# A change to a kernel

A Trainium2 kernel in Tile for eight cores. Each change is traced through the code before it is run; then its result is given, and at the end why.

## The inputs

From the reference program:

~~~python
D_MODEL = 1024
BATCH = 1
SEQ = 256
DEPTH = 2
GRID_W = 64
CTX_LEN = 256
N_BRANCH = 4
BRANCH_W = 256
ML_HEADS = 4
ML_DH = 64
ML_CHUNK = 128
CONV_W = 3
DA_HEADS = 4
DA_DK = 32
DA_DV = 64
Q_BLOCK = 128
ROPE_BASE = 10000.0
FN_GROUPS = 4
FN_GD = 64
SG_GROUPS = 4
SG_GD = 64
SG_CHUNK = 128
D_FF = 2816
EPS = 1e-6
COL_SIZES = (2 * ML_HEADS * ML_DH, ML_HEADS * ML_DH, ML_HEADS * ML_DH, 4 * ML_HEADS,
             2 * DA_HEADS * DA_DK, 2 * DA_HEADS * DA_DK, DA_HEADS * DA_DV,
             FN_GROUPS * FN_GD, SG_GROUPS * SG_GD, SG_GROUPS * SG_GD, N_BRANCH * D_MODEL)
IN_WIDTH = sum(COL_SIZES)
kernel_name = 'hybrid_mlstm_diffattn_fnet_sgu_dit_trunk'
_first_inputs = setup_float32
_narrow_inputs = setup_float32
~~~

The reference program's inputs, by name, type and shape, before any split over the cores:

~~~text
x: bfloat16 [1, 256, 1024]
c: bfloat16 [1, 1024]
ctx: bfloat16 [1, 256, 1024]
c_ctx: bfloat16 [1024]
w_ada: bfloat16 [2, 1024, 6144]
b_ada: bfloat16 [2, 6144]
norm_g: bfloat16 [2, 4, 1024]
w_in: bfloat16 [2, 1024, 6672]
ml_conv_w: bfloat16 [2, 3, 512]
ml_conv_b: bfloat16 [2, 512]
ml_gate_b: bfloat16 [2, 2, 2, 4]
ml_norm: bfloat16 [2, 256]
da_lam: bfloat16 [2, 4, 32]
da_subln: bfloat16 [2, 64]
sg_norm: bfloat16 [2, 256]
sg_w: bfloat16 [2, 4, 128, 128]
sg_b: bfloat16 [2, 4, 128]
w_branch: bfloat16 [2, 4, 256, 1024]
w_out: bfloat16 [2, 1024, 1024]
ffn_up: bfloat16 [2, 1024, 5632]
ffn_conv_w: bfloat16 [2, 3, 2816]
ffn_conv_b: bfloat16 [2, 2816]
ffn_down: bfloat16 [2, 2816, 1024]
~~~

## The kernel

This version passes the check below. Parts that the changes do not touch are left out, as marked.

~~~python
import math
import ml_dtypes
import numpy as np
import concourse.bass as bass
from concourse import mybir
G = [list(range(8))]
A = mybir.AluOpType
F = mybir.ActivationFunctionType
BF = mybir.dt.bfloat16
F32 = mybir.dt.float32
C8 = ("core_a", "core_b", "hbm")
C4 = ("core_a", "core_b")
EPS = 1e-6
# ... lines 14 to 32 left out
def _constants():
# ... lines 34 to 82 left out
    for half in range(2):
        k = half * 128 + np.arange(128)
        for b in range(2):
# ... lines 86 to 90 left out
            tp = k[None, :]
# ... lines 92 to 96 left out
class Sched:
# ... lines 98 to 103 left out
    def bank(self, key, shape, dtype=F32):
        self.banks[key] = (shape, dtype)
    def op(self, name, eng, dur, fn, deps=(), ready=0.0, uses=(), lat=0.0, tail=0.0, boost=0.0):
        assert name not in self.ops, name
        for d in deps:
            assert d in self.ops, (name, d)
        self.ops[name] = dict(name=name, eng=eng, dur=dur, fn=fn, deps=list(deps), ready=ready, uses=list(uses),
                              lat=lat, tail=tail, boost=boost, idx=len(self.ops))
    def xfer(self, name, dur, deps, **kw):
        self.op(name, "DQ", dur, lambda: None, deps, lat=0.9, **kw)
# ... lines 114 to 184 left out
class Pre:
    def __init__(self, S, p):
        self.S, self.p = S, p
    def n(self, k):
        return k[1:] if k[0] == "/" else self.p + k
    def bank(self, key, shape, dtype=F32):
        self.S.bank(self.n(key), shape, dtype)
    def op(self, name, eng, dur, fn, deps=(), ready=0.0, uses=(), lat=0.0, tail=0.0):
        self.S.op(self.n(name), eng, dur, fn, [self.n(d) for d in deps], ready, [self.n(k) for k in uses], lat, tail)
    def xfer(self, name, dur, deps, **kw):
        self.S.xfer(self.n(name), dur, [self.n(d) for d in deps], **kw)
# ... lines 196 to 202 left out
class Boost:
    def __init__(self, S):
        self.S = S.S if isinstance(S, Boost) else S
    def op(self, *a, **k):
        self.S.op(*a, **k, boost=6.0)
    def __getattr__(self, k):
        return getattr(self.S, k)
    def __getitem__(self, k):
        return self.S[k]
class Net:
    def __init__(self, tc, ins, outs, pools):
        self.tc, self.nc, self.ins, self.outs = tc, tc.nc, ins, outs
        self.per, self.wk, self.ps = pools
# ... lines 216 to 258 left out
        nc, per = self.nc, self.per
# ... lines 260 to 267 left out
        self.ident = self.cb[:, 0, :]
        self.mats = self.cb[:, 6:12, :]
        self.wl = [dict(), dict()]
        self.xraw = per.tile([128, 2, 256], BF, name="xraw")
        self.loads_(self.cb[:, 0:2, :], dr["cb"][:, 0:2, :])
        for st, nm in ((0, "ctx"), (1, "x")):
# ... lines 274 to 281 left out
    def load_small(self):
        ins, sm, h64 = self.ins, self.smrows, self.h * 64
# ... lines 284 to 291 left out
        per, ins, dr = self.per, self.ins, self.dr
# ... lines 293 to 298 left out
        per, dr = self.per, self.dr
# ... lines 300 to 306 left out
    def load_ada(self, l, after=None, depth=None):
        w = self.per.tile([128, 8, 768], BF, name="wada", tag="wada")
        src = self.ins["w_ada"][l].rearrange("(k p) f -> p k f", p=128)
# ... lines 310 to 316 left out
        per = self.per
# ... lines 318 to 320 left out
    def row_ops(self, S, ready):
        nc, per = self.nc, self.per
# ... lines 323 to 327 left out
        def r1():
            nc.vector.tensor_tensor(lt[:], la[:, :, :, 0, :], la[:, :, :, 1, :], A.mult)
            nc.vector.tensor_reduce(ls[:], lt[:].rearrange("p l a c -> p (l a) c"), mybir.AxisListType.X, A.add)
        def r2():
# ... lines 332 to 346 left out
    def fixed(self):
        nc, per = self.nc, self.per
        self.nhalf = per.tile([128, 8], F32, name="nhalf")
        nc.vector.memset(self.nhalf[:], -0.5)
        self.epsb = per.tile([128, 2], F32, name="epsb")
        nc.vector.memset(self.epsb[:, 0:1], EPS)
        nc.vector.memset(self.epsb[:, 1:2], 4.0 * EPS)
        self.pair = per.tile([128, 128], F32, name="pairf")
# ... lines 355 to 358 left out
        self.xo = [None, None]
# ... lines 360 to 376 left out
    def load_mixer(self, l, after=None):
        per, ins = self.per, self.ins
# ... lines 379 to 392 left out
        self.wl[l].update(fm=fm, tm=tm, ow=ow, wsr=wsr)
# ... lines 394 to 406 left out
    def load_fm(self, l, after=None):
# ... lines 408 to 411 left out
    def load_ow(self, l, after=None):
# ... lines 413 to 418 left out
    def load_gates(self, l, after=None):
        per, ins = self.per, self.ins
# ... lines 421 to 430 left out
        self.wl[l].update(wg=wg, wb=wb)
    def load_wout(self, l, after=None):
        wo = self.per.tile([128, 8, 1024], BF, name="wout", tag="wout")
        src = self.ins["w_out"][l].rearrange("(k p) f -> p k f", p=128)
# ... lines 435 to 437 left out
    def load_up(self, l, after=None):
        up = self.per.tile([128, 8, 704], BF, name="wup", tag="wup")
        src = self.ins["ffn_up"][l].rearrange("(k p) f -> p k f", p=128)
# ... lines 441 to 446 left out
    def load_dn(self, l, after=None):
# ... lines 448 to 452 left out
    def start_ops(self, S, hraw, hT):
        nc, per = self.nc, self.per
        op, bank = S.op, S.bank
# ... lines 456 to 459 left out
        op("s.pair", "DVE", 0.1, lambda: nc.vector.tensor_copy(self.pair[:], self.cb[:, 1, :]), (), 3.0)
        cv = self.cv
        op("s.rowc", "PE", 0.1, lambda: nc.tensor.transpose(S["s.rowc"][:], self.rowc[:], self.ident[0:16, 0:16]), (), 4.2, ["s.rowc"])
        op("s.cv", "DVE", 0.1, lambda: nc.vector.tensor_copy(cv[:], S["s.rowc"][:]), ["s.rowc"], 0, ["s.rowc"])
        op("s.rowb", "PE", 0.1, lambda: nc.tensor.transpose(S["s.rowb"][:], self.rowb[:], self.ident[0:12, 0:12]), (), 7.3, ["s.rowb"])
        op("s.bv", "DVE", 0.1, lambda: nc.vector.tensor_copy(self.bv[:], S["s.rowb"][:]), ["s.rowb"], 0, ["s.rowb"])
        op("s.rows", "PE", 0.1, lambda: nc.tensor.transpose(S["s.rows"][:], self.rows[:], self.ident[0:64, 0:64]), (), 10.2, ["s.rows"])
        op("s.vec", "DVE", 0.1, lambda: nc.vector.tensor_copy(vec[:], S["s.rows"][:]), ["s.rows"], 0, ["s.rows"])
        ng = per.tile([128, 16], F32, name="cng")
        sc = per.tile([128, 16], F32, name="csc")
        op("s.ng", "DVE", 0.1, lambda: nc.vector.tensor_scalar(ng[:], cv[:], -1.0, 80.0, A.mult, A.min), ["s.cv"])
# ... lines 471 to 477 left out
        mod = per.tile([128, 8, 12], F32, name="mod0")
        self.coll(S, "s.c", lambda: [hraw[:, 0], hraw[:, 1], mod[:]], 3, [])
        xs = []
        for st in (0, 1):
            def cpy(st=st):
                self.xo[st] = per.tile([128, 256], F32, name="xo%d" % st, tag="xo%d" % st, bufs=2)
# ... lines 484 to 487 left out
            xn = self.lz([128, 256], BF, name="xn%d" % st)
            hs = self.lz([128, 8, 32], BF, name="hs%d" % st)
            bank(t + "pt", [128, 2, 128], BF)
            op(t + "xn", "DVE", 0.27, lambda st=st, r=r, xn=xn: nc.vector.tensor_scalar(xn[:], self.xo[st][:], r[:], None, A.mult), [t + "r"])
            def tp(xn=xn, t=t):
                for j in range(2):
                    nc.tensor.transpose(S[t + "pt"][:, j, :], xn[:, j * 128:(j + 1) * 128], self.ident)
# ... lines 495 to 497 left out
            def send(st=st, hs=hs, t=t):
# ... lines 499 to 509 left out
        for k in range(8):
            def mm(k=k):
                for b in range(6):
                    nc.tensor.matmul(S["s.pm"][:, b, :], lhsT=W["ada"][:, k, b * 128:(b + 1) * 128], rhs=self.sct[:, k, :],
                                     start=(k == 0 and b == 0), stop=(k == 7), skip_group_check=True)
            op("s.mm%d" % k, "PE", 0.17, mm, prev, (5.4, 6.0, 7.3, 8.4)[k // 2], ["s.pm"])
            prev = ["s.mm%d" % k]
        op("s.sn", "DVE", 0.1, lambda: nc.vector.tensor_tensor(
            snd[:], S["s.pm"][:], self.bv[:, 0:6].unsqueeze(2).to_broadcast([128, 6, 2]), A.add), prev + ["s.bv"], 0, ["s.pm"], boost=9.0)
# ... lines 519 to 527 left out
        rb = per.tile([128, 2, 2, 256], BF, name="modB0")
# ... lines 529 to 535 left out
        hd = []
        for st in (0, 1):
# ... lines 538 to 550 left out
        for st in (0, 1):
# ... lines 552 to 561 left out
        sm = self.smrows
# ... lines 563 to 578 left out
    def warm(self, S, name, n, deps, ready=0.0):
# ... lines 580 to 582 left out
            S.op("%s.%d" % (name, i), "PE", 0.107, lambda: self.nc.tensor.matmul(
                S[name][:], lhsT=self.ident, rhs=self.cb[:, 0, :], start=True, stop=True), prev, ready, [name], boost=-50.0)
# ... lines 585 to 591 left out
    def mixer_ops(self, S, l, hT, R, hd):
# ... lines 593 to 597 left out
        ident = self.ident
        op, bank = S.op, S.bank
# ... lines 600 to 609 left out
        def chain(name, key, out, pairs, n, cols, parts, ready=0.0, deps=()):
# ... lines 611 to 624 left out
        for st in (0, 1):
# ... lines 626 to 632 left out
            def gins(st=st, key=key):
                g = S[key][:, :, 192:208].rearrange("p b (d w h) -> p b d w h", d=2, w=2)
                for d in range(2):
                    src = g[:, :, d, :, bass.ds(h, 1)].rearrange("p b w o -> p b (w o)")
                    if d == 1:
                        src = src[:, ::-1, :]
# ... lines 639 to 643 left out
        def f(w):
            return gin[:].rearrange("p d q w -> p (d q) w")[:, :, w]
        ab = self.lz([128, 8], F32, name="gab")
        ex = self.lz([128, 8], F32, name="gex")
        ln = self.lz([128, 8], F32, name="gln")
        lc = self.lz([128, 2, 8], F32, name="glc")
        hl = self.lz([128, 2, 2, 8], BF, name="ghl")
# ... lines 651 to 674 left out
        def pr():
# ... lines 676 to 701 left out
            op("mo%d" % d, "DVE", 0.13, lambda d=d: nc.vector.tensor_copy(mo[:, d, lo:2, :], m_own(d, lo, 2)), ["mr"])
        hTo = self.lz([128, 2, 8, 128], BF, name="hTo")
        for st in own:
            op("hTo%d" % st, "DVE", 0.34, lambda st=st: nc.vector.tensor_copy(hTo[:, st], hT[:, st, :, bass.ds(s * 128, 128)]), hdep(st), hr(st))
        if l == 0:
            self.row_ops(S, R["dft"] + 1.5)
        r3, r4, r2 = (["r3"], ["r4"], ["r2"]) if l == 0 else ([], [], [])
# ... lines 709 to 714 left out
        for st in (0, 1):
            prev = [chain("pq%d" % st, "pq%d" % st, lambda st=st: S["pq%d" % st][:], lambda k, st=st: (W["fm"][:, k, 0:128], hT[:, st, k, :]),
                          8, 256, 4, max(hr(st), R["fq"]), list(prev) + hdep(st))]
            w = [self.pv[:, 0, 8 + 3 * l + j:9 + 3 * l + j] for j in range(3)]
            op("qk%d" % st, "ACT", 0.45, lambda st=st, w=w: nc.scalar.activation(
                qxb[:, st, :], S["pq%d" % st][:], F.Identity, scale=w[1], bias=self.pv[:, 0, 14 + l:15 + l]), prev + ["/s.spc"], 0, ["pq%d" % st])
            def conv(st=st, w=w):
                nc.vector.scalar_tensor_tensor(qxb[:, st, 1:256], S["pq%d" % st][:, 0:255], w[0], qxb[:, st, 1:256], A.mult, A.add)
                nc.vector.scalar_tensor_tensor(qxb[:, st, 0:255], S["pq%d" % st][:, 1:256], w[2], qxb[:, st, 0:255], A.mult, A.add)
            op("cv%d" % st, "DVE", 0.92, conv, ["qk%d" % st], 0, ["pq%d" % st])
            op("qt%d" % st, "ACT", 0.27, lambda st=st: nc.scalar.activation(
                qth[:, st, :], qxb[:, st, :], F.Tanh, scale=0.5), ["cv%d" % st, "ld0"])
            op("qs%d" % st, "DVE", 0.34, lambda st=st: nc.vector.scalar_tensor_tensor(
                qkT[:, st, :], qth[:, st, :], 1.0, qxb[:, st, :], A.add, A.mult), ["qt%d" % st])
        for st in own:
            bank("qo%d" % st, [128, 128])
        qown = self.qown
        for st in own:
            op("qo%d" % st, "PE", 0.07, lambda st=st: nc.tensor.matmul(
                S["qo%d" % st][:], lhsT=self.mats[:, 0, :], rhs=qkT[:, st, bass.ds(s * 128, 128)], start=True, stop=True),
                ["qs%d" % st], R["cb"], ["qo%d" % st])
            op("qown%d" % st, "DVE", 0.2, lambda st=st: nc.vector.tensor_copy(qown[64:128, st, :], S["qo%d" % st][64:128, :]), ["qo%d" % st], 0, ["qo%d" % st])
# ... lines 737 to 739 left out
        def sel(d):
            return ident[0:2, d:d + 1].to_broadcast([2, 128])
        em = [self.lz([128, 2, 2, 128], F32, name="em%d" % d) for d in range(2)]
        eu = self.lz([128, 2, 2, 128], F32, name="eu")
        emt = self.lz([128, 2, 2], F32, name="emt")
        mt = self.lz([128, 2, 2], F32, name="mt")
        for d in range(2):
            key = "mb%d" % d
            bank(key, [128, 2, 2, 128])
            def mbf(d=d, key=key):
                mb = S[key]
                for j in range(2):
                    reg = mb[:, j, lo:2, :]
                    nc.tensor.matmul(reg, lhsT=ident, rhs=self.mbig[:, d, j, :].unsqueeze(1).to_broadcast([128, no, 128]),
                                     start=(j == 0), stop=False, skip_group_check=True)
                    nc.tensor.matmul(reg, lhsT=sel(d), rhs=m_own(d, lo, 2), start=False, stop=(j == 1), skip_group_check=True)
            def emf(d=d, key=key):
                for j in range(2):
                    for st in own:
                        nc.scalar.activation(em[d][:, j, st, :], S[key][:, j, st, :], F.Exp, scale=-1.0, bias=abias(d, st, j))
            op("mb%d" % d, "PE", 0.45 * no, mbf, ["mr"], R["mbig"], [key])
# ... lines 761 to 767 stand in the diff
            op("ema", "DVE", 0.07 + 0.27 * no, eaf, ["mb1", "a4"], 0, [key])
            op("em1", "ACT", 0.04 + 0.22 * no, lambda ea=ea: nc.scalar.activation(em[1][:, :, lo:2, :], ea[:, :, lo:2, :], F.Exp), ["ema", "ld0"])
        bank("mu", [128, 2, 128])
# ... lines 771 to 777 stand in the diff
        op("mu", "PE", 0.24, muf, ["mr"], R["cb"], ["mu"])
        op("eub", "DVE", 0.6, ebf, ["mu", "a4"], 0, ["mu"])
        op("eu", "ACT", 0.48, lambda: nc.scalar.activation(eu[:], eb[:], F.Exp), ["eub", "ld0"])
        bank("mc", [128, 2, 2])
        def mcf():
            for d in range(2):
                for st in own:
                    nc.tensor.matmul(S["mc"][:, d, st:st + 1], lhsT=mo[:, d, st, :], rhs=ident[0:2, d:d + 1], start=True, stop=True)
        op("mc", "PE", 0.1, mcf, ["mo0", "mo1"], 0, ["mc"])
        op("mt", "DVE", 0.08, lambda: nc.vector.tensor_tensor(mt[:, :, lo:2], S["mc"][:, :, lo:2], fo[:, :, lo:2], A.add), ["mc", "fo"], 0, ["mc"])
        op("emt", "ACT", 0.1, lambda: nc.scalar.activation(emt[:, :, lo:2], mt[:, :, lo:2], F.Exp, scale=-1.0), ["mt", "ld0"])
        bank("sp", [128, 2, 2, 128])
        bank("su", [128, 2, 128])
# ... lines 791 to 796 left out
        for st in own:
# ... lines 798 to 801 left out
        for d in range(2):
            op("pm%d" % d, "DVE", 0.07 + 0.27 * no, lambda d=d: nc.vector.tensor_tensor(
                pm[:, d, :, lo:2, :], em[d][:, :, lo:2, :], S["sp"][:, :, lo:2, :], A.mult),
                ["em%d" % d] + ["sp%d" % st for st in own], 0, ["sp"])
        op("pu", "DVE", 0.6, lambda: nc.vector.tensor_tensor(pu[:], eu[:], S["su"][:].unsqueeze(1).to_broadcast([128, 2, 2, 128]), A.mult),
           ["eu", "su"], 0, ["su"])
# ... lines 808 to 817 left out
        for st in own:
# ... lines 819 to 822 left out
        h1 = self.lz([128, 2, 2, 64], F32, name="h1")
# ... lines 824 to 847 left out
        for st in (0, 1):
# ... lines 849 to 852 left out
            op("uw%d" % i, "DVE", 0.34, lambda i=i: nc.vector.tensor_tensor(uw[:, i, :], S["pd1"][:], self.rope[:, i, :], A.mult),
               ["pd1"], R["rope"], ["pd1"])
# ... lines 855 to 865 left out
        for st in (0, 1):
            op("kT%d" % st, "ACT", 0.27, lambda st=st: nc.scalar.copy(kT[0:64, st, :], S["pk%d" % st][:]), ["pk%d" % st], 0, ["pk%d" % st])
        for st in own:
# ... lines 869 to 878 left out
        for st in own:
            op("pz%d" % st, "PE", 0.13 * (st + 1), lambda st=st: pz(st), ["uw0", "uw1"] if st else ["uw2"], R["cb"], ["pz%d" % st])
            op("qz%d" % st, "DVE", 0.33, lambda st=st: nc.vector.tensor_copy(qz[0:64, :, st, :], S["pz%d" % st][:]), ["pz%d" % st], 0, ["pz%d" % st])
        odn = {}
        for st in own:
            nmz = self.nmz
            if st == 0:
                bank("sc0", [128, 2, 256])
                def sc0():
                    for c in range(2):
                        nc.tensor.matmul(S["sc0"][:, c, :], lhsT=qz[0:64, c, 0, :], rhs=kT[0:64, 0, :], start=True, stop=True)
# ... lines 890 to 898 left out
                    op(key, "PE", 0.27, lambda c=c, key=key: nc.tensor.matmul(
                        S[key][:], lhsT=qz[0:64, c, 1, :], rhs=kT[0:64].rearrange("p t n -> p (t n)"), start=True, stop=True),
                        ["qz1", "kT0", "kT1"], 0, [key])
                    op("mx1%d" % c, "DVE", 0.6, lambda c=c, key=key: nc.vector.tensor_reduce(
                        nmz[:, 1, 3 * c:3 * c + 1], S[key][:], mybir.AxisListType.X, A.max, negate=True), [key], 0, [key])
# ... lines 904 to 943 left out
            op("dpost%d" % st, "DVE", 0.2, lambda rs=rs, o2=o2, od=od, okey=okey: nc.vector.scalar_tensor_tensor(
                od[:], S[okey][:, 1, 0:64], rs[:, 1:2], o2[:, 0, :], A.mult, A.add), ["do%d" % st], 0, [okey])
# ... lines 946 to 962 left out
        for st in own:
# ... lines 964 to 990 left out
        for st in own:
# ... lines 992 to 995 left out
            def vnf(st=st, vt=vt):
                gv = gl[:, st, 64:320].rearrange("p (g c) -> p g c", g=4)[:, bass.ds(h, 1), :].rearrange("p o c -> p (o c)")
                nc.vector.scalar_tensor_tensor(vt[:], gv, sgv[:, st, 0:1], self.nrow[:, l, 128:192], A.subtract, A.mult)
            op("vt%d" % st, "DVE", 0.2, vnf, ["bn%d" % st])
            op("vn%d" % st, "ACT", 0.15, lambda st=st, vn=vn, vt=vt: nc.scalar.activation(vn[:], vt[:], F.Copy, scale=rg[:, st:st + 1]),
               ["s.r", "vt%d" % st])
            op(key, "PE", 0.05, lambda vn=vn, key=key: nc.tensor.matmul(S[key][:], lhsT=wsT[:], rhs=vn[:], start=True, stop=True), ["vn%d" % st, "wsT"], 0, [key])
            op("fsg%d" % st, "DVE", 0.2, lambda st=st, key=key: nc.vector.scalar_tensor_tensor(
                fs[:, st, 64:128], S[key][:], self.pv[:, 0, 16 + l:17 + l], gl[:, st, 0:64], A.add, A.mult), [key], 0, [key])
# ... lines 1005 to 1014 left out
            op(ka, "PE", 0.27, faf, ["tms%d" % st], R["dft"], [ka])
            op("fac%d" % st, "ACT", 0.27, lambda ka=ka, fa=fa: nc.scalar.copy(fa[:], S[ka][:]), [ka], 0, [ka])
            op(ky, "PE", 0.1, fyf, ["fac%d" % st], 0, [ky])
            op("fyc%d" % st, "ACT", 0.16, lambda st=st, ky=ky: nc.scalar.copy(fs[:, st, 0:64], S[ky][:]), [ky], 0, [ky])
        op("ld0b", "ACT", 1.28, lambda: nc.scalar.preload_act_table(F.Exp), ["m.r", "d.r", "s.r"] + ["fyc%d" % st for st in own])
        th = self.lz([128, 4, 2, 256], BF, name="gth")
        for i, g in enumerate((0, 1, 2, 3)):
            key = "X%d" % g
            bank(key, [128, 2, 256])
            prev = (["X%d" % (g - 2)] if i >= 2 else []) + hdep(0 if no == 2 else 1) + hdep(1)
            chain(key, key, lambda key=key: S[key][:, lo:2, :], lambda k, g=g: (W["wg"][:, k, g, :], hT[:, lo:2, k, :]), 8, 256 * no, 4,
                  max(R["h1"], R["wg"] + R["wgs"] * g), prev)
            op("th%d" % g, "ACT", 0.04 + 0.22 * no, lambda g=g, key=key: nc.scalar.activation(
                th[:, g, lo:2, :], S[key][:, lo:2, :], F.Tanh, scale=0.5), [key, "ld0b"], 0, [key])
        brr = self.lz([128, 8, 2, 256], BF, name="brr", tag="x8")
        ysum = self.lz([128, 2, 256], BF, name="ysum")
# ... lines 1031 to 1037 stand in the diff
                bank(key, [128, 2, 128], BF)
                snd = self.lz([128, 2, 128], BF, name="brs%d" % gp)
                def trf(src=src, key=key):
                    for st in own:
                        nc.tensor.transpose(S[key][:, st, :], src[:, st, :], ident)
                def send(i=i, gp=gp, snd=snd):
                    cc = self.cc
                    inc = cc.remote_dma_broadcast_einops(brr[:, :, gp, n:256], snd[:].rearrange("p a b -> p (a b)")[:, n:256],
                                                         remote_sem=cc.sems[i], repeat="R p f -> S p R f")
                    cc.wait_inc(cc.sems[i], inc, acquire=[brr[:, :, gp, :]])
                op(key, "PE", 0.1 * no, trf, deps, 0, [key])
                op("trc%d" % gp, "DVE", 0.07 * (no + 1), lambda snd=snd, key=key: nc.vector.tensor_copy(snd[:, lo:2, :], S[key][:, lo:2, :]), [key], 0, [key])
                op("sendt%d" % gp, "Pool", 0.1, send, ["trc%d" % gp, "cbr"])
                S.xfer("send%d" % gp, 0.73 * no, ["sendt%d" % gp])
            for i, st in enumerate(own):
                for gp, pair in ((1, (2, 3)), (0, (0, 1))):
                    keys = ["py%d%d" % (st, g) for g in pair]
                    for key in keys:
                        bank(key, [128, 256])
                    def pyf(st=st, gp=gp, keys=keys):
                        for hh in range(4):
                            for e in range(2):
                                src = brr[e * 64:e * 64 + 64, 2 * hh:2 * hh + 2, gp, st * 128:(st + 1) * 128]
                                nc.tensor.matmul(S[keys[e]][:], lhsT=W["wb"][e * 64:e * 64 + 64, gp, hh, :], rhs=src, start=(hh == 0), stop=(hh == 3))
                    pn_ = "pyp%d%d" % (st, gp)
                    op(pn_, "PE", 0.6, pyf, ["send%d" % gp], R["wb"], keys)
                    for g, key in zip(pair, keys):
                        op("ty%d%d" % (st, g), "DVE", 0.34, lambda st=st, g=g, key=key: nc.vector.scalar_tensor_tensor(
                            th[:, g, st, :], th[:, g, st, :], 1.0, S[key][:], A.add, A.mult), [pn_, "th%d" % g], 0, [key])
                key = "ys%d" % st
                bank(key, [128, 256])
                def ysf(j, g, st=st, key=key):
                    nc.tensor.matmul(S[key][:], lhsT=ident, rhs=th[:, g, st, :], start=(j == 0), stop=(j == 3))
# ... lines 1071 to 1074 left out
                op("ysc%d" % st, "ACT", 0.27, lambda st=st, key=key: nc.scalar.copy(ysum[:, st, :], S[key][:]), prev, 0, [key])
                def ysend(i=i, st=st):
                    cc = self.cc
                    inc = cc.remote_dma_broadcast_einops(yr[st][:], ysum[:, st, :].rearrange("p (s n) -> p s n", n=32),
                                                         remote_sem=cc.sems[2 + i], rearrange="R p S n -> S p R n")
# ... lines 1080 to 1083 left out
    def lz(self, shape, dtype, **kw):
        return Lazy(lambda: self.wk.tile(shape, dtype, **kw))
    def coll(self, S, name, outs, sems, deps):
# ... lines 1087 to 1092 left out
    def bcast(self, i, out, in_, acquire, **kw):
        cc = self.cc
        inc = cc.remote_dma_broadcast_einops(out, in_, remote_sem=cc.sems[i], **kw)
        cc.wait_inc(cc.sems[i], inc, acquire=[acquire])
    def rows_rstd(self, S, t, src, deps, uses, eps, act, extra=()):
# ... lines 1098 to 1100 left out
        junk = self.lz([128, 256], BF, name="junk", tag="junk", bufs=2)
        ss = self.lz([128, 1], F32, name="ssq" + t.replace(".", ""))
# ... lines 1103 to 1111 left out
        else:
            ms = self.lz([128, 1], F32, name="mm" + t.replace(".", ""))
# ... lines 1114 to 1116 left out
    def residual_ops(self, S, l, which, st, yo, dep, eps, act, out=None):
        if st == 0:
            S = Boost(S)
        nc = self.nc
        t = "%d%d.%d.y" % (l, which, st)
        r = self.rows_rstd(S, t, lambda: S[yo][:], [dep], [yo], eps, act)
        tt = self.lz([128, 256], F32, name="rt%d" % st)
        def f1():
            nc.vector.scalar_tensor_tensor(tt[:], S[yo][:], r[:], self.wl[l]["rb"][:, st, which, :], A.mult, A.mult)
        def f2():
            if out is None:
                xo = self.per.tile([128, 256], F32, name="xo%d%d%d" % (l, which, st), tag="xo%d" % st, bufs=2)
            else:
                xo = out
            nc.vector.tensor_tensor(xo[:], tt[:], self.xo[st][:], A.add)
            self.xo[st] = xo
        S.op(t + "t", "DVE", 0.4, f1, [t + "r", "mod.rb" if l else "s.rb%d" % st], 0, [yo])
        S.op(t + "x", "DVE", 0.34, f2, [t + "t"])
        return t + "x"
    def norm_ops(self, S, l, which, st, dep, act, hT, sem, opened, extra=()):
        if st == 0:
            S = Boost(S)
        nc = self.nc
        t = "%d%d.%d." % (l, which, st)
        r = self.rows_rstd(S, t, lambda: self.xo[st][:], [dep], [], EPS, act)
        xn = self.lz([128, 256], BF, name="xn%d" % st)
        S.op(t + "xn", "DVE", 0.27, lambda: nc.vector.tensor_scalar(xn[:], self.xo[st][:], r[:], None, A.mult), [t + "r"])
        S.bank(t + "pt", [128, 2, 128], BF)
        def tp():
            for j in range(2):
                nc.tensor.transpose(S[t + "pt"][:, j, :], xn[:, j * 128:(j + 1) * 128], self.ident)
        S.op(t + "tp", "PE", 0.2, tp, [t + "xn"], 0, [t + "pt"])
        t1 = self.lz([128, 4, 2, 32], F32, name="hm%d" % st)
        hs = self.lz([128, 8, 32], BF, name="hs%d" % st)
        def h1():
            sc = self.wl[l]["sc"]
            nc.vector.tensor_tensor(t1[:], S[t + "pt"][:].rearrange("p j (q n) -> p q j n", n=32),
                                    sc[:, which, :, st].rearrange("p (q j) -> p q j", j=2).unsqueeze(3).to_broadcast([128, 4, 2, 32]), A.mult)
        def h2():
            nc.vector.tensor_tensor(hs[:], t1[:].rearrange("p a b n -> p (a b) n"),
                                    self.wl[l]["m"][:, 3 * which, :, st:st + 1].to_broadcast([128, 8, 32]), A.add)
        def send():
            self.bcast(sem, hT[:, st].rearrange("p k (r n) -> p k r n", n=32), hs[:], hT[:, st], repeat="R p k n -> S p k R n")
# ... lines 1160 to 1165 stand in the diff
        nc, W = self.nc, self.wl[l]
        key = "%d.wo%d" % (l, st)
        S.bank(key, [128, 256])
        def wo(k0, k1):
            for k in range(k0, k1):
                for q in range(4):
                    i = nc.tensor.matmul(S[key][q * 32:(q + 1) * 32, :], lhsT=yr[st][:, k, :], rhs=W["wo"][:, k, q * 256:(q + 1) * 256],
                                         start=(k == 0), stop=(k == 7), tile_position=(0, q * 32))
            return i
        S.op(key, "PE", 1.1, lambda: wo(0, 8), ["M%d.ysend%d" % (l, st)], ready, [key])
        return key
    def ffn_ops(self, S, l, st, hT, hd, silu, sem, opened, dr, ready):
        nc, W = self.nc, self.wl[l]
        t = "F%d%d." % (l, st)
# ... lines 1180 to 1182 left out
        for ch in range(3):
            n = 128 if ch < 2 else 96
            key, kc = t + "pa%d" % ch, t + "pc%d" % ch
            S.bank(key, [128, 256])
            S.bank(key + "G", [128, 256])
            def up(ag, k0, k1, key=key, ch=ch, n=n):
                o = ag * 352 + ch * 128
                for k in range(k0, k1):
                    i = nc.tensor.matmul(S[key + "G" * ag][0:n, :], lhsT=W["up"][:, k, o:o + n], rhs=hT[:, st, k, :], start=(k == 0), stop=(k == 7))
                return i
            S.op(key + "a0", "PE", 4 * 256 * COL, lambda up=up: up(0, 0, 4), [hd], ready, [key], **B)
            S.op(key + "a1", "PE", 4 * 256 * COL, lambda up=up: up(0, 4, 8), [key + "a0"], ready, [key], **B)
            S.op(key + "g0", "PE", 4 * 256 * COL, lambda up=up: up(1, 0, 4), [key + "a1"], ready, [key + "G"], **B)
            S.op(key + "g1", "PE", 4 * 256 * COL, lambda up=up: up(1, 4, 8), [key + "g0"], ready, [key + "G"], **B)
            w = [self.pv[0:n, ch, 3 * l + j:3 * l + j + 1] for j in range(3)]
            cv = self.lz([128, 256], F32, name="cv", tag="cv", bufs=3)
            si = self.lz([128, 256], BF, name="si", tag="si", bufs=3)
            S.op(key + "c", "ACT", 0.45, lambda key=key, n=n, cv=cv, w=w, ch=ch: nc.scalar.activation(
                cv[0:n, :], S[key][0:n, :], F.Identity, scale=w[1], bias=self.pv[0:n, ch, 6 + l:7 + l]), [key + "a1"], 0, [key], **B)
            def conv(key=key, n=n, cv=cv, w=w):
                nc.vector.scalar_tensor_tensor(cv[0:n, 1:256], S[key][0:n, 0:255], w[0], cv[0:n, 1:256], A.mult, A.add)
                nc.vector.scalar_tensor_tensor(cv[0:n, 0:255], S[key][0:n, 1:256], w[2], cv[0:n, 0:255], A.mult, A.add)
            S.op(kc, "DVE", 0.92, conv, [key + "c"], 0, [key], **B)
            S.op(kc + "s", "ACT", 0.27, lambda n=n, si=si, cv=cv: nc.scalar.activation(
                si[0:n, :], cv[0:n, :], F.Silu), [kc, silu], **B)
# ... lines 1208 to 1227 left out
        S.op(t + "sendt", "Pool", 0.1, lambda: self.bcast(sem, dr[:], ds[:], dr[:], rearrange="R p S b n -> S p R b n"),
# ... lines 1229 to 1241 left out
    def mod_ops(self, S, sem, opened, mod):
# ... lines 1243 to 1246 left out
        sc = per.tile([128, 2, 8, 2], F32, name="modA1")
        mg = per.tile([128, 2, 8, 2], BF, name="modG1")
        rb = per.tile([128, 2, 2, 256], BF, name="modB1")
# ... lines 1250 to 1252 left out
        def mm():
            for k in range(8):
                for b in range(6):
                    nc.tensor.matmul(S["mod.pm"][:, b, :], lhsT=W["ada"][:, k, b * 128:(b + 1) * 128], rhs=self.sct[:, k, :],
                                     start=(k == 0 and b == 0), stop=(k == 7), skip_group_check=True)
        def send():
            self.bcast(sem, mod[:], snd[:].rearrange("p a b -> p (a b)"), mod[:], repeat="R p f -> S p R f")
        def fa():
            for q, (mi, gi) in enumerate(((1, 0), (4, 2))):
                nc.vector.scalar_tensor_tensor(sc[:, q], m[:, mi], 1.0, gv[:, gi].unsqueeze(2).to_broadcast([128, 8, 2]), A.add, A.mult)
            for q, (mi, gi) in enumerate(((2, 1), (5, 3))):
                nc.vector.tensor_tensor(mg[:, q], m[:, mi], gv[:, gi].unsqueeze(2).to_broadcast([128, 8, 2]), A.mult)
        def fb():
            for i in range(2):
                for j in range(2):
                    for q in range(4):
                        nc.tensor.matmul(S["mod.pb"][q * 32:(q + 1) * 32, i, j * 128:(j + 1) * 128],
                                         lhsT=mg[:, i, 2 * q + j, 1:2].to_broadcast([128, 32]), rhs=self.ident, start=True, stop=True)
        S.op("mod.mm", "PE", 1.3, mm, [opened, "ldm1"], 57.0, ["mod.pm"])
        S.op("mod.sn", "DVE", 0.1, lambda: nc.vector.tensor_tensor(
            snd[:], S["mod.pm"][:], self.bv[:, 6:12].unsqueeze(2).to_broadcast([128, 6, 2]), A.add), ["mod.mm"], 0, ["mod.pm"])
        S.op("mod.send", "Pool", 0.1, send, ["mod.sn", opened], lat=2.0)
        S.op("mod.a", "DVE", 0.4, fa, ["mod.send"], 66.0)
        S.bank("mod.pb", [128, 2, 256])
        S.op("mod.b", "PE", 0.5, fb, ["mod.a"], 0, ["mod.pb"])
        S.op("mod.rb", "ACT", 0.48, lambda: nc.scalar.copy(rb[:, 1], S["mod.pb"][:]), ["mod.b"], 0, ["mod.pb"])
    def body(self):
# ... lines 1280 to 1282 left out
        def hbuf():
            return self.lz([128, 2, 8, 256], BF, name="hT", tag="hT", bufs=2)
        def table(name, load, deps):
            S.op(name, "ACT", 1.28, load, deps)
        def ld6():
            return nc.scalar.preload_act_table_set("natural_log_exp_and_others")
        def ld18():
            return nc.scalar.preload_act_table(F.Silu)
        R0 = dict(h0=0.0, h1=0.0, tm=10.5, gb=13.5, fq=16.0, fd=17.5, cb=18.7, rope=19.0, mbig=19.4, dft=19.8, ow=24.5, wg=25.8, wgs=1.45, wb=33.0)
        R1 = {k: 0.0 for k in R0}
        M0 = Pre(S, "M0.")
        hraw, hT0 = hbuf(), hbuf()
        hd0 = self.start_ops(S, hraw, hT0)
        S.op("ld0", "SP", 0.0, lambda: self.load_rest(S.inst["s.a0"]), ["s.a0"])
        self.warm(S, "s.w", 25, ["s.mm7"])
        yr = self.mixer_ops(M0, 0, hT0, R0, [["/" + k for k in hd0[st]] for st in (0, 1)])
        ths = ["M0.th%d" % g for g in range(4)] + ["M0.gelu0", "M0.gelu1", "M0.oth0", "M0.oth1"]
        table("ld6.00", ld6, ths)
        hT1, hT2 = hbuf(), hbuf()
        dr = [self.lz([128, 8, 8, 32], BF, name="dr%d" % st) for st in (0, 1)]
# ... lines 1303 to 1325 stand in the diff
        table("ld6.10", ld6, ["M1.th%d" % g for g in range(4)] + ["M1.gelu1", "M1.oth1"])
        hT3 = hbuf()
# ... lines 1328 to 1336 stand in the diff
        xb = self.lz([128, 256], BF, name="xb")
        x = self.residual_ops(S, 1, 1, 1, k, k, EPS, "ld6.11", xb)
        S.op("ev", "Pool", 0.1, lambda: self.bcast(2, ev[:], xb[:], ev[:], repeat="R p f -> S p R f"), [x, "c1b"], lat=2.0)
        o = self.outs[0][0].rearrange("(r n) (q c) -> q n r c", n=32, q=4)
        def outs():
            for q in range(4):
                (nc.sync if q % 2 else nc.scalar).dma_start(out=o[q], in_=ev[q * 32:q * 32 + 32, :, :])
        S.op("out", "ACT", 0.1, outs, ["ev"])
        S.run()
        self.cm.__exit__(None, None, None)
        self.S = S
def kernel(tc, ins, outs):
    with tc.sbuf_pool(name="per", bufs=1) as per, tc.sbuf_pool(name="wk", bufs=1) as wk, \
            tc.psum_pool(name="ps", bufs=8) as ps:
# ... lines 1351 to 1356 left out
~~~

## The check

Each version is built for the chip and then run in the instruction-level simulator with its race detector on. The run must end, and the outputs must be finite and agree with the reference within bounds. A version can fail by a data race, a semaphore race, a deadlock, NaN or inf, wrong values, a read of memory that it has not written, or a refusal by the build. The simulator fills memory that was never written with NaN and refuses most reads of bytes that still belong to an earlier tile. Tile gives a tile its slot at its first write; tiles of one tag take their slots in the order in which the code first writes them, while other ready work may be reordered; a deadlock over slots is found when the kernel is built.

## Change 1, to the kernel above

~~~diff
--- before.py
+++ after.py
@@ -761,7 +761,7 @@
             if d == 0:
                 op("em0", "ACT", 0.5 * no, emf, ["mb0", "a4", "ld0"], 0, [key])
                 continue
-            ea = self.lz([128, 2, 2, 128], F32, name="ema")
+            ea = em[1]
             def eaf(key=key, ea=ea):
                 nc.vector.tensor_tensor(ea[:, :, lo:2, :], a[:, 1, :].rearrange("p (t j) -> p j t", t=2)[:, :, lo:2].unsqueeze(3).to_broadcast([128, 2, no, 128]),
                                         S[key][:, :, lo:2, :], A.subtract)
@@ -771,7 +771,7 @@
         def muf():
             for d in range(2):
                 nc.tensor.matmul(S["mu"][:, d, :], lhsT=sel(d), rhs=m_own(d, 1, 2).rearrange("o t n -> o (t n)"), start=True, stop=True)
-        eb = self.lz([128, 2, 2, 128], F32, name="eub")
+        eb = eu
         def ebf():
             nc.vector.tensor_tensor(eb[:], a[:, :, 0:2].unsqueeze(3).to_broadcast([128, 2, 2, 128]),
                                     S["mu"][:].unsqueeze(2).to_broadcast([128, 2, 2, 128]), A.subtract)
@@ -1031,7 +1031,7 @@
         yr = [self.lz([128, 8, 32], BF, name="yr%d" % st) for st in (0, 1)]
         n = 128 * lo
         self.coll(S, "cbr", lambda: [brr[:, :, 1, :], brr[:, :, 0, :]] + [yr[st][:] for st in own], 2 + no,
-                       ["/00.0.ssendt", "/00.1.ssendt", "/s.mt"] if l == 0 else ["/10.0.send0", "/10.1.send1", "/mod.send"])
+                       ["/00.0.ssendt", "/00.1.ssendt", "/s.mt"] if l == 0 else ["/01.0.send0", "/01.1.send1", "/mod.send"])
         if True:
             for i, (gp, src, deps) in enumerate(((1, fs, ["fsg%d" % st for st in own] + ["fyc%d" % st for st in own]), (0, md, ["mdm", "mdd"]))):
                 key = "tr%d" % gp
@@ -1160,6 +1160,118 @@
         S.op(t + "h1", "DVE", 0.34, h1, [t + "tp", "s.a1"] + list(extra), 0, [t + "pt"])
         S.op(t + "h2", "DVE", 0.34, h2, [t + "h1"])
         S.op(t + "sendt", "Pool", 0.1, send, [t + "h2", opened])
+        S.xfer(t + "send%d" % st, 1.46, [t + "sendt"])
+        return t + "send%d" % st
+    def split_ops(self, S, tag, src, n, deps, ready=0.0):
+        nc = self.nc
+        hl = self.per.tile([128, 2, n], BF, name="hl" + tag.replace(".", ""))
+        def f():
+            nc.vector.tensor_copy(hl[:, 0], src())
+            nc.vector.tensor_tensor(hl[:, 1], src(), hl[:, 0], A.subtract)
+        S.op(tag, "DVE", 0.16, f, deps, ready)
+        return hl
+    def arow_ops(self, S, tag, hl, col, dep, ready=0.0):
+        nc = self.nc
+        out = self.per.tile([128, 256], F32, name="ar" + tag.replace(".", ""))
+        S.bank(tag + "p", [128, 256])
+        def mm():
+            for j in range(2):
+                for q in range(4):
+                    for p in range(2):
+                        c = col(2 * q + j)
+                        nc.tensor.matmul(S[tag + "p"][q * 32:(q + 1) * 32, j * 128:(j + 1) * 128],
+                                         lhsT=hl[:, p, c:c + 1].to_broadcast([128, 32]), rhs=self.ident, start=(p == 0), stop=(p == 1))
+        S.op(tag + "p", "PE", 0.5, mm, [dep], ready, [tag + "p"])
+        S.op(tag, "ACT", 0.27, lambda: nc.scalar.copy(out[:], S[tag + "p"][:]), [tag + "p"], 0, [tag + "p"])
+        return out
+    def s0_ops(self, S, tag, x, dep, ready=0.0):
+        nc = self.nc
+        t = tag.replace(".", "")
+        junk = self.lz([128, 256], BF, name="junk", tag="junk", bufs=2)
+        ss = self.lz([128, 1], F32, name="s0" + t)
+        o = self.lz([128, 2], F32, name="s0o" + t)
+        S.bank(tag + "0p", [128, 1])
+        def f():
+            nc.vector.tensor_scalar(o[:, 0:1], S[tag + "0p"][:], -1.0, None, A.mult)
+            nc.vector.tensor_scalar(o[:, 1:2], S[tag + "0p"][:], EPS, None, A.add)
+        S.op(tag + "0s", "ACT", 0.4, lambda: nc.scalar.activation(junk[:], x()[:], F.Square, accum_out=ss[:]), dep, ready)
+        S.op(tag + "0p", "PE", 0.1, lambda: nc.tensor.matmul(S[tag + "0p"][:], lhsT=self.pair[:], rhs=ss[:], start=True, stop=True), [tag + "0s"], 0, [tag + "0p"])
+        S.op(tag + "0", "DVE", 0.15, f, [tag + "0p"], 0, [tag + "0p"])
+        return o
+    def resnorm_ops(self, S, l, which, ln, wn, st, yo, dep, eps, act, hT, sem, opened, arow, adep, bhl, s0, s0dep):
+        if st == 0:
+            S = Boost(S)
+        nc = self.nc
+        t = "%d%d.%d." % (l, which, st)
+        tt = t.replace(".", "")
+        stat = self.lz([128, 3], F32, name="st" + tt)
+        sm = self.lz([128, 8], F32, name="sm" + tt)
+        yg = self.lz([128, 256], F32, name="yg%d" % st)
+        ya = self.lz([128, 256], F32, name="ya%d" % st)
+        xa = self.lz([128, 256], F32, name="xa%d" % st)
+        uu = ya
+        jd = self.lz([128, 256], BF, name="jd")
+        junk = self.lz([128, 256], BF, name="junk", tag="junk", bufs=2)
+        junk2 = self.lz([128, 256], BF, name="junk", tag="junk", bufs=2)
+        xn = self.lz([128, 256], BF, name="xn%d" % st)
+        hs = self.lz([128, 8, 32], BF, name="hs%d" % st)
+        xout = self.lz([128, 256], F32, name="xo%d%d%d" % (l, which, st), tag="xo%d" % st, bufs=2)
+        rb = "mod.rb" if l else "s.rb%d" % st
+        r1, r2 = sm[:, 0:1], sm[:, 1:2]
+        X = lambda: self.xo[st]
+        S.op(t + "xa", "DVE", 0.34, lambda: nc.vector.tensor_tensor(xa[:], X()[:], arow[:], A.mult), [adep] + s0dep)
+        S.op(t + "yg", "DVE", 0.34, lambda: nc.vector.tensor_tensor(yg[:], S[yo][:], self.wl[l]["rb"][:, st, which, :], A.mult), [dep, rb], 0, [yo])
+        S.op(t + "sy", "ACT", 0.36, lambda: nc.scalar.activation(junk[:], S[yo][:], F.Square, accum_out=stat[:, 2:3]), [dep], 0, [yo])
+        S.op(t + "s1", "DVE", 0.4, lambda: nc.vector.tensor_tensor_reduce(
+            jd[:], X()[:], yg[:], 2.0, 0.0, A.mult, A.add, stat[:, 1:2]), [t + "yg"] + s0dep)
+        S.op(t + "s2", "ACT", 0.4, lambda: nc.scalar.activation(junk2[:], yg[:], F.Square, accum_out=stat[:, 0:1]), [t + "yg"])
+        S.op(t + "ya", "DVE", 0.34, lambda: nc.vector.tensor_tensor(ya[:], yg[:], arow[:], A.mult), [t + "yg", adep])
+        S.bank(t + "pr", [128, 3])
+        S.op(t + "pr", "PE", 0.13, lambda: nc.tensor.matmul(S[t + "pr"][:], lhsT=self.pair[:], rhs=stat[:], start=True, stop=True),
+             [t + "sy", t + "s1", t + "s2"], 0, [t + "pr"])
+        e = self.epsb[:, 0:1] if eps == EPS else self.epsb[:, 1:2]
+        def q12():
+            nc.vector.scalar_tensor_tensor(sm[:, 2:3], sm[:, 6:7], r1, sm[:, 7:8], A.mult, A.add)
+            nc.vector.scalar_tensor_tensor(sm[:, 3:4], sm[:, 2:3], r1, s0[:, 0:1], A.mult, A.max)
+            if not act:
+                nc.vector.tensor_tensor(sm[:, 3:4], sm[:, 3:4], s0[:, 1:2], A.add)
+        S.op(t + "pc", "DVE", 0.07, lambda: nc.vector.tensor_copy(sm[:, 6:8], S[t + "pr"][:, 0:2]), [t + "pr"], 0, [t + "pr"])
+        if act:
+            S.op(t + "ln", "ACT", 0.15, lambda: nc.scalar.activation(r1, S[t + "pr"][:, 2:3], F.Ln, bias=e), [t + "pr", act], 0, [t + "pr"])
+            S.op(t + "r", "ACT", 0.1, lambda: nc.scalar.activation(r1, r1, F.Exp, scale=-0.5), [t + "ln"])
+            S.op(t + "q", "DVE", 0.15, q12, [t + "r", t + "pc"] + s0dep)
+            S.op(t + "ln2", "ACT", 0.15, lambda: nc.scalar.activation(r2, sm[:, 3:4], F.Ln, bias=s0[:, 1:2]), [t + "q"])
+            S.op(t + "r2", "ACT", 0.1, lambda: nc.scalar.activation(r2, r2, F.Exp, scale=-0.5), [t + "ln2"])
+        else:
+            S.op(t + "ms", "DVE", 0.07, lambda: nc.vector.tensor_scalar(sm[:, 4:5], S[t + "pr"][:, 2:3], eps, None, A.add), [t + "pr"], 0, [t + "pr"])
+            S.op(t + "r", "Pool", 0.5, lambda: nc.gpsimd.tensor_tensor(r1, sm[:, 4:5], self.nhalf[:, 0:1], A.pow), [t + "ms"])
+            S.op(t + "q", "DVE", 0.22, q12, [t + "r", t + "pc"] + s0dep)
+            S.op(t + "r2", "Pool", 0.5, lambda: nc.gpsimd.tensor_tensor(r2, sm[:, 3:4], self.nhalf[:, 0:1], A.pow), [t + "q"])
+        S.op(t + "u", "DVE", 0.4, lambda: nc.vector.scalar_tensor_tensor(uu[:], ya[:], r1, xa[:], A.mult, A.add), [t + "r", t + "ya", t + "xa"])
+        S.op(t + "xn", "DVE", 0.27, lambda: nc.vector.tensor_scalar(xn[:], uu[:], r2, None, A.mult), [t + "u", t + "r2"])
+        S.bank(t + "pt", [128, 2, 128])
+        def tb():
+            for j in range(2):
+                for p in range(2):
+                    i = nc.tensor.matmul(S[t + "pt"][:, j, :].rearrange("p (q n) -> p q n", n=32), lhsT=self.ident,
+                                         rhs=bhl[:, p].rearrange("p (q j t) -> p j t q", j=2, t=2)[:, j, st, :].unsqueeze(2).to_broadcast([128, 4, 32]),
+                                         start=(j == 0 and p == 0), stop=False, skip_group_check=True)
+            return i
+        def tp():
+            for j in range(2):
+                nc.tensor.matmul(S[t + "pt"][:, j, :], lhsT=xn[:, j * 128:(j + 1) * 128], rhs=self.ident, start=False, stop=True, skip_group_check=True)
+        S.op(t + "tb", "PE", 0.25, tb, [t + "pr", adep], 0, [t + "pt"])
+        S.op(t + "tp", "PE", 0.15, tp, [t + "xn", t + "tb"], 0, [t + "pt"])
+        def h(j, f):
+            return lambda: f(hs[:].rearrange("p (q j) n -> p j q n", j=2)[:, j], S[t + "pt"][:, j, :].rearrange("p (q n) -> p q n", n=32))
+        S.op(t + "h0", "DVE", 0.2, h(0, nc.vector.tensor_copy), [t + "tp"], 0, [t + "pt"])
+        S.op(t + "h1", "ACT", 0.17, h(1, nc.scalar.copy), [t + "tp"], 0, [t + "pt"])
+        def xf():
+            nc.vector.scalar_tensor_tensor(xout[:], yg[:], r1, X()[:], A.mult, A.add)
+            self.xo[st] = xout
+        S.op(t + "x", "DVE", 0.4, xf, [t + "r", t + "xa", t + "s1"])
+        S.op(t + "sendt", "Pool", 0.1, lambda: self.bcast(
+            sem, hT[:, st].rearrange("p k (r n) -> p k r n", n=32), hs[:], hT[:, st], repeat="R p k n -> S p k R n"), [t + "h0", t + "h1", opened])
         S.xfer(t + "send%d" % st, 1.46, [t + "sendt"])
         return t + "send%d" % st
     def wout_ops(self, S, l, st, yr, ready):
@@ -1303,23 +1415,34 @@
         mod = self.per.tile([128, 8, 12], F32, name="mod1")
         self.coll(S, "c0b", lambda: [hT1[:, 0], hT1[:, 1], dr[0][:], dr[1][:], hT2[:, 0], hT2[:, 1], mod[:]], 7,
                   ["M0.ysend0", "M0.ysend1"])
-        hd = []
+        hd, s0 = [], []
+        m0, sc0 = self.wl[0]["m"], self.wl[0]["sc"]
+        a0 = self.split_ops(S, "as0", lambda: sc0[:, 1].rearrange("p k t -> p (k t)"), 16, ["s.a1"], 25.0)
+        b0 = self.split_ops(S, "bs0", lambda: m0[:, 3].rearrange("p k t -> p (k t)"), 16, ["s.ms"], 25.0)
+        ar0 = [self.arow_ops(S, "ar0%d" % st, a0, lambda k, st=st: 2 * k + st, "as0", 25.0) for st in (0, 1)]
+        for st in (0, 1):
+            s0.append(self.s0_ops(S, "z%d" % st, lambda st=st: self.xo[st], ["s.x%d" % st], 25.0))
         for st in (0, 1):
             k = self.wout_ops(S, 0, st, yr, 40.0)
-            x = self.residual_ops(S, 0, 0, st, k, k, 4.0 * EPS, "ld6.00")
-            hd.append(self.norm_ops(S, 0, 1, st, x, "ld6.00", hT1, st, "c0b"))
+            hd.append(self.resnorm_ops(S, 0, 0, 0, 1, st, k, k, 4.0 * EPS, "ld6.00", hT1, st, "c0b", ar0[st], "ar0%d" % st, b0, s0[st], ["z%d0" % st]))
         S.op("ldm1", "SP", 0.0, lambda: (self.load_ada(1, S.inst["M0.ysc1"]), self.load_dn(0)), ["M0.ysc1"])
-        table("ld18.0", ld18, ["01.0.r", "01.1.r"])
+        table("ld18.0", ld18, ["00.0.r2", "00.1.r2"])
         hd2 = []
         self.warm(S, "w01", 60, ["0.wo1"])
         ks = [self.ffn_ops(S, 0, st, hT1, hd[st], "ld18.0", 2 + st, "c0b", dr[st], 46.0) for st in (0, 1)]
         S.op("ldg1", "SP", 0.0, lambda: (self.load_mixer(1, S.inst["F00.pa1a0"]), self.load_fm(1), self.load_ow(1), self.load_gates(1)), ["F00.pa1a0", "ldm1"])
         self.mod_ops(S, 6, "c0b", mod)
         table("ld6.01", ld6, ["F0%d.pc%ds" % (st, ch) for st in (0, 1) for ch in range(3)])
+        m1, sc1 = self.wl[1]["m"], self.wl[1]["sc"]
+        a1 = self.split_ops(S, "as1", lambda: sc1[:].rearrange("p w k t -> p (w k t)"), 32, ["mod.a"])
+        b10 = self.split_ops(S, "bs10", lambda: m1[:, 0].rearrange("p k t -> p (k t)"), 16, ["mod.send"], 66.0)
+        b11 = self.split_ops(S, "bs11", lambda: m1[:, 3].rearrange("p k t -> p (k t)"), 16, ["mod.send"], 66.0)
+        ar1 = [self.arow_ops(S, "ar1%d" % st, a1, lambda k, st=st: 2 * k + st, "as1") for st in (0, 1)]
+        ar2 = self.arow_ops(S, "ar2", a1, lambda k: 16 + 2 * k + 1, "as1")
         for st in (0, 1):
             a = "ld6.01" if st else None
-            x = self.residual_ops(S, 0, 1, st, ks[st], ks[st], EPS, a)
-            hd2.append(self.norm_ops(S, 1, 0, st, x, a, hT2, 4 + st, "c0b", ["mod.a"]))
+            z = self.s0_ops(S, "y%d" % st, lambda st=st: self.xo[st], ["00.%d.x" % st])
+            hd2.append(self.resnorm_ops(S, 0, 1, 1, 0, st, ks[st], ks[st], EPS, a, hT2, 4 + st, "c0b", ar1[st], "ar1%d" % st, b10, z, ["y%d0" % st, "bs10"]))
         M1 = Pre(S, "M1.")
         yr1 = self.mixer_ops(M1, 1, hT2, R1, [["/" + k] for k in hd2])
         S.op("ldf1", "SP", 0.0, lambda: (self.load_wout(1, S.inst["M1.T10"]), self.load_up(1), self.load_dn(1)), ["M1.T10", "ldg1"] + ["F0%d.pd7" % st for st in (0, 1)])
@@ -1328,9 +1451,9 @@
         ev = self.lz([128, 8, 256], BF, name="ev", tag="x8")
         self.coll(S, "c1b", lambda: [hT3[:, 1], dr[0][:], ev[:]], 3, ["M1.ysend1"])
         k = self.wout_ops(S, 1, 1, yr1, 0)
-        x = self.residual_ops(S, 1, 0, 1, k, k, 4.0 * EPS, "ld6.10")
-        h3 = self.norm_ops(S, 1, 1, 1, x, "ld6.10", hT3, 0, "c1b")
-        table("ld18.1", ld18, ["11.1.r"])
+        z = self.s0_ops(S, "w1", lambda: self.xo[1], ["01.1.x"])
+        h3 = self.resnorm_ops(S, 1, 0, 1, 1, 1, k, k, 4.0 * EPS, "ld6.10", hT3, 0, "c1b", ar2, "ar2", b11, z, ["w10", "bs11"])
+        table("ld18.1", ld18, ["10.1.r2"])
         self.warm(S, "w11", 70, ["1.wo1"])
         k = self.ffn_ops(S, 1, 1, hT3, h3, "ld18.1", 1, "c1b", dr[0], 0)
         table("ld6.11", ld6, ["F11.pc%ds" % ch for ch in range(3)])
~~~

### Trace

1. Hunks in order.
 - Mixer: `ea = em[1]` and `eb = eu` replace two 2 KiB work tiles.
 - `cbr`: two dependency names change from `/10.*` to `/01.*`.
 - New methods: `split_ops`, `arow_ops`, `s0_ops`, `resnorm_ops`. They add tiles `hl*`, `ar*`, `s0*`, `st*`, `sm*`, `yg/ya/xa`, `jd`, tag `xo0/xo1` in `wk`, and PSUM banks `*p`, `*0p`, `pr`, `pt` (now F32).
 - Body, layer 0: split and row ops, `z0/z1`, `resnorm_ops`; `ld18.0` waits on `r2`.
 - Body, 0 to 1: `as1`, `bs10`, `bs11`, `ar1*`, `ar2`, `y0/y1`.
 - Body, layer 1: `w1`, `resnorm_ops`; `ld18.1` waits on `10.1.r2`.

2. In-place exponentials. `eaf` writes `em[1][:, :, lo:2, :]`, then `em1` runs Exp with the same access pattern as input and output on ScalarE. `pm1` waits on `em1`. Only `em0` uses `emf`, because of the `continue`, so nothing else writes `em[1]`. `ebf` writes all of `eu`, `eu` exponentiates it, and `pu` waits on `eu`. Element maps are identical, so the overlap is exact. Closed.

3. Names. `t = "%d%d.%d." % (l, which, st)`. The calls give `00.0.`, `00.1.`, `01.0.`, `01.1.`, `10.1.`. The transfer is `t + "send%d"`, so `/01.0.send0` and `/01.1.send1` exist before the second mixer, as `Pre.n` strips the slash. `00.0.r2` and `10.1.r2` are defined in the `if act` branch. `s0_ops` ends in `tag + "0"`: `z00`, `z10`, `y00`, `y10`, `w10`, which match the dependency lists. `s.x%d` and `s.ms` would be defined in left-out lines, so nothing is concluded from them.

4. Algebra. `yg = y*rb`. `stat` holds sum yg², 2·sum x·yg and sum y². After `pair`, `q12` forms `(S2*r1 + S1)*r1`, takes the max with `-s0`, and adds `s0+EPS` as Ln bias or by an add. That is mean(x²) of the new x plus EPS. `u = ya*r1 + xa` is (x + r·yg) times the scale row, and `xn = u*r2`. This matches the old residual, norm and scale, with the shift added by `tb`. Closed as arithmetic.

5. Which x is read? `X` and `x()` resolve `self.xo[st]` when the op is emitted, and `xf` replaces it. `x` waits on `r`, `xa`, `s1`; `xa` waits on `s0dep`, so `z`, `xa` and `s1` come before the replacement. `y` waits on `00.%d.x`, `w1` on `01.1.x`. The final `residual_ops` reads `self.xo[1]`, and no printed edge ties it to `10.1.x`: `h3` is `10.1.send1`, whose ancestors are `h0` and `h1`. The scheduler's lines are left out. The final read lies behind the whole feed-forward and `10.1.x` is ready at `r`, so DVE slack makes the bad order unlikely, though not excluded.

6. Slots. Tag `xo1` in `wk` gets three tiles over two slots: `xo001`, `xo011`, `xo101`. The third needs the first free; the first's readers are `y1` and the `01.1` ops `xa`, `s1`, `x`, all ahead of `10.1.x`. `junk` has two slots and each tile has one writer and no reader. No cycle shows.

7. PSUM accumulation in `pt`. `tb` starts only at `j == 0 and p == 0`. The Trainium skill's PSUM page says that first matmul clears the written bits of the whole 2 KiB bank on its quadrants, and later ones overwrite where clear and add where set. For j=0: p=0 overwrites, p=1 adds. For j=1: p=0 overwrites clear columns, p=1 adds. `tp` then adds `xn` transposed, waiting on `tb`. M is 128, so all quadrants are covered. The bank is F32 [128,2,128], 1 KiB. Closed.

8. `arow_ops` rows. For j=0, q=0 the pair p=0, p=1 is contiguous with start then stop; q=3 writes partitions 96 to 127. At j=1 the start clears only finished groups' bits, not data. `c = 2k+st` with k=2q+j fits 16 columns, and `16 + 2*k + 1` reaches 31 of 32. Closed.

9. New operands. `yg` has one PSUM input and one SBUF input. `h0` (VectorE) and `h1` (ScalarE) read one bank, as do `yg` and `sy`; Tile serializes a same-bank pair of engines within a tensor. GpSimd `pow` touches only SBUF. `tensor_tensor_reduce` writes BF16 `jd` but sums into F32 `stat`. No objection from these.

10. Split sources. `as0` and `as1` flatten `sc`. In layer 1 it is `per.tile([128, 2, 8, 2], F32)`, element steps 16, 2, 1, so `"p w k t -> p (w k t)"` merges to one dim of 32 at step 1. Good.

11. `bs10` flattens `m1[:, 0].rearrange("p k t -> p (k t)")`. What are the steps of k and t? The bytes behind `m` are `mod = self.per.tile([128, 8, 12], F32, name="mod1")`. `send` fills it with `repeat="R p f -> S p R f"`, so rank (k) has step 12. The row f is `snd[:].rearrange("p a b -> p (a b)")` of [128,6,2], so modulation index has step 2 and stream step 1. `fa` uses `m[:, mi]` as [128,8,2], directly after `mod.send`; no printed op in `mod_ops` copies `mod` to another tile. The line binding `m` is left out, but with these users it has to be a view with w step 2, k step 12, t step 1.

12. Running that flatten: element offsets are 0, 1, 12, 13, 24, 25, ..., 84, 85. One [step, count] pair of 16 would need the k step to equal 2. It is 12, because six modulations sit inside each rank's row. An access pattern is a list of one [step, count] pair per dimension, so (k t) cannot be a single dimension. `m1[:, 3]` gives 6, 7, 18, 19, and fails alike. The old `h2` kept k apart: `[:, 3 * which, :, st:st + 1]`. Other groupings in the kernel join contiguous dims or a dim of size one, such as `"p o c -> p (o c)"`.

13. Is the expression reached? The `src` lambda is called twice in `f` of `split_ops`, for `hl[:, 0]` and `hl[:, 1]`, when `S.run()` emits the instructions. It is on no conditional path. If layer 0's `m0` is the same kind of view of `mod0` [128,8,12], `bs0` meets it earlier; that line is not printed.

14. Space. `ar*` adds five 1 KiB rows, `yg/ya/xa` six, and the `wk` `xo` tags four; some tiles vanish. The total cannot be formed from the printed lines.

15. Weighing. Arithmetic, banks and most orders close; the missing edge to `10.1.x` is improbable. The non-mergeable flatten of `m1` is met on every schedule while the instructions are being built, before anything runs. The forecast is a refusal at build by the access-pattern code; the remaining doubt is the unprinted binding of `m`.

Verdict before the run: the build refuses it (chance of passing: 30 in 100).

### Result

The version passed the check.

## Why change 1 passed

A near version was refused by the build:

~~~text
ValueError: I-1185: both tensor inputs of this Vector instruction are in PSUM, and the engine takes the second as zeros. Copy one of them to SBUF first
I-1185 was traced at kernel.py:1478
~~~

From that version to this one:

~~~diff
--- before.py
+++ after.py
@@ -1206,5 +1206,5 @@
         tt = t.replace(".", "")
         stat = self.lz([128, 3], F32, name="st" + tt)
-        sm = self.lz([128, 6], F32, name="sm" + tt)
+        sm = self.lz([128, 8], F32, name="sm" + tt)
         yg = self.lz([128, 256], F32, name="yg%d" % st)
         ya = self.lz([128, 256], F32, name="ya%d" % st)
@@ -1232,12 +1232,13 @@
         e = self.epsb[:, 0:1] if eps == EPS else self.epsb[:, 1:2]
         def q12():
-            nc.vector.scalar_tensor_tensor(sm[:, 2:3], S[t + "pr"][:, 0:1], r1, S[t + "pr"][:, 1:2], A.mult, A.add)
+            nc.vector.scalar_tensor_tensor(sm[:, 2:3], sm[:, 6:7], r1, sm[:, 7:8], A.mult, A.add)
             nc.vector.scalar_tensor_tensor(sm[:, 3:4], sm[:, 2:3], r1, s0[:, 0:1], A.mult, A.max)
             if not act:
                 nc.vector.tensor_tensor(sm[:, 3:4], sm[:, 3:4], s0[:, 1:2], A.add)
+        S.op(t + "pc", "DVE", 0.07, lambda: nc.vector.tensor_copy(sm[:, 6:8], S[t + "pr"][:, 0:2]), [t + "pr"], 0, [t + "pr"])
         if act:
             S.op(t + "ln", "ACT", 0.15, lambda: nc.scalar.activation(r1, S[t + "pr"][:, 2:3], F.Ln, bias=e), [t + "pr", act], 0, [t + "pr"])
             S.op(t + "r", "ACT", 0.1, lambda: nc.scalar.activation(r1, r1, F.Exp, scale=-0.5), [t + "ln"])
-            S.op(t + "q", "DVE", 0.15, q12, [t + "r"] + s0dep, 0, [t + "pr"])
+            S.op(t + "q", "DVE", 0.15, q12, [t + "r", t + "pc"] + s0dep)
             S.op(t + "ln2", "ACT", 0.15, lambda: nc.scalar.activation(r2, sm[:, 3:4], F.Ln, bias=s0[:, 1:2]), [t + "q"])
             S.op(t + "r2", "ACT", 0.1, lambda: nc.scalar.activation(r2, r2, F.Exp, scale=-0.5), [t + "ln2"])
@@ -1245,5 +1246,5 @@
             S.op(t + "ms", "DVE", 0.07, lambda: nc.vector.tensor_scalar(sm[:, 4:5], S[t + "pr"][:, 2:3], eps, None, A.add), [t + "pr"], 0, [t + "pr"])
             S.op(t + "r", "Pool", 0.5, lambda: nc.gpsimd.tensor_tensor(r1, sm[:, 4:5], self.nhalf[:, 0:1], A.pow), [t + "ms"])
-            S.op(t + "q", "DVE", 0.22, q12, [t + "r"] + s0dep, 0, [t + "pr"])
+            S.op(t + "q", "DVE", 0.22, q12, [t + "r", t + "pc"] + s0dep)
             S.op(t + "r2", "Pool", 0.5, lambda: nc.gpsimd.tensor_tensor(r2, sm[:, 3:4], self.nhalf[:, 0:1], A.pow), [t + "q"])
         S.op(t + "u", "DVE", 0.4, lambda: nc.vector.scalar_tensor_tensor(uu[:], ya[:], r1, xa[:], A.mult, A.add), [t + "r", t + "ya", t + "xa"])
~~~

The rule is in the Trainium skill's PSUM page and in the message: a VectorE instruction may take at most one tensor input from PSUM. With two, the second reads as zeros, silently on the chip. Pointer scalars do not count.

The place most easily broken is the first instruction of `q12`. It needs columns 0 and 1 of the `pair` matmul's result, both in `S[t + "pr"]`. In this version it reads `sm[:, 6:7], r1, sm[:, 7:8]`, all SBUF. The line that keeps it right is `nc.vector.tensor_copy(sm[:, 6:8], S[t + "pr"][:, 0:2])`, with one PSUM input. `q` waits on `t + "pc"` in both branches, and the tile grew from `[128, 6]` to `[128, 8]`, so columns 6 and 7 exist.

The near version passed `S[t + "pr"][:, 0:1]` and `S[t + "pr"][:, 1:2]` to that instruction, with `r1` between them as the scalar. I-1185 names two PSUM tensor inputs. It does not name the op, but among the lines that differ this is the only VectorE instruction with two PSUM tensor inputs, and the version without it was built. On a chip (not run) the term from `stat[:, 1:2]` would be lost and `r2` would be wrong.

`yg` and `ya` keep one PSUM input or none, so they are legal.

The trace in hindsight. Steps 11 and 12 together led to the false forecast: "it has to be a view with w step 2, k step 12, t step 1" and "(k t) cannot be a single dimension". Two things were assumed unchecked: how the unprinted `m` is laid out, and that `rearrange` refuses such a grouping. The build accepted `m1[:, 0].rearrange("p k t -> p (k t)")`, so at least one is false; the printed lines do not say which. Step 13 confirms only that the expression is reached. Step 15 then made the refusal its forecast; it named the unprinted binding of `m` as its remaining doubt, but not that `rearrange` might accept the grouping.

Step 9 checked `yg`, `sy`, `h0`, `h1`, `pow` and `tensor_tensor_reduce`, but never the operands of `q12`. Step 4 used `q12` only as algebra. The printed `pc` copy would have shown why the tensor inputs of its first instruction are SBUF.

Step 5's suspicion remains: the passing version prints no edge from `10.1.x` to the final `residual_ops`. This run's values agreed with the reference; another emission order is not run.

To carry over. When a change feeds matmul results into a two-tensor VectorE instruction, list each tensor input's memory: at most one may be PSUM, and any SBUF copy must come before every reader, in columns that hold nothing still needed. A refusal forecast should not rest on the layout of a view whose binding is not printed.
